# A change to a kernel

A Trainium2 kernel in Tile for eight cores. Each change is traced through the code before it is run; then its result is given, and at the end why.

## The inputs

From the reference program:

~~~python
D_MODEL = 2048
BATCH = 1
SEQ = 512
DEPTH = 1
N_MIXERS = 2
N_HEADS = 16
HEAD_DIM = 128
N_KV_GROUPS = 4
HEADS_PER_GROUP = N_HEADS // N_KV_GROUPS
CMP_BLOCK = 32
CMP_STRIDE = 16
CMP_HIDDEN = 2 * HEAD_DIM
SEL_BLOCK = 64
SEL_TOPK = 16
WINDOW = 512
Q_BLOCK = 128
N_GATES = 3
KV_WIDTH = N_KV_GROUPS * HEAD_DIM
NSA_IN_COLS = N_HEADS * HEAD_DIM + 6 * KV_WIDTH + N_GATES * N_HEADS
REL_BUCKETS = 32
REL_MAX_DIST = 128
SSM_GROUP = 16
SSM_GROUPS = D_MODEL // SSM_GROUP
SSM_STATE = 64
D_FF = ((8 * D_MODEL + 2) // 3 + 255) // 256 * 256
N_NSA_LAYERS = (DEPTH + N_MIXERS - 1) // N_MIXERS
N_S5_LAYERS = DEPTH // N_MIXERS
RMS_EPS = 1e-6
NEG_INF = -1e30
FORCE_SCORE = 1e9
kernel_name = "nsa_s5_interleaved_hybrid"
~~~

The reference program's inputs, by name, type and shape, before any split over the cores:

~~~text
x: bfloat16 [1, 512, 2048]
rel_bias: bfloat16 [32, 16]
mix_norm_g: bfloat16 [1, 2048]
ffn_norm_g: bfloat16 [1, 2048]
final_norm_g: bfloat16 [2048]
nsa_w_in: bfloat16 [1, 2048, 5168]
nsa_w_out: bfloat16 [1, 2048, 2048]
cmp_pos_k: bfloat16 [1, 32, 128]
cmp_w1_k: bfloat16 [1, 4096, 256]
cmp_w2_k: bfloat16 [1, 256, 128]
cmp_pos_v: bfloat16 [1, 32, 128]
cmp_w1_v: bfloat16 [1, 4096, 256]
cmp_w2_v: bfloat16 [1, 256, 128]
s5_A_re: bfloat16 [0, 128, 64]
s5_A_im: bfloat16 [0, 128, 64]
s5_log_dt: bfloat16 [0, 128]
s5_B_re: bfloat16 [0, 128, 64, 16]
s5_B_im: bfloat16 [0, 128, 64, 16]
s5_C_re: bfloat16 [0, 128, 16, 64]
s5_C_im: bfloat16 [0, 128, 16, 64]
s5_D: bfloat16 [0, 2048]
s5_w_glu: bfloat16 [0, 2048, 4096]
ffn_w_in: bfloat16 [1, 2048, 11264]
ffn_w_out: bfloat16 [1, 5632, 2048]
~~~

## The kernel

This version passes the check below.

~~~python
import math
import numpy as np
from concourse import mybir
import concourse.bass as bass
BF = mybir.dt.bfloat16
FH = mybir.dt.float16
F32 = mybir.dt.float32
I32 = mybir.dt.int32
AF = mybir.ActivationFunctionType
ALU = mybir.AluOpType
AX = mybir.AxisListType
ET = mybir.EngineType
D = 2048
EPS = 1e-6
NEG = -1e30
SCALE = 128.0 ** -0.5
GROUPS = [list(range(8))]
HB = ((2, 3), (0, 1))
CH = ((0, 4), (4, 6), (6, 8))
KB = 1024
EXP_SET = "natural_log_exp_and_others"
def input_shard_spec():
    all8 = ("core_a", "core_b", "hbm")
    return {
        "rel_bias": (None, all8),
        "nsa_w_out": (None, None, all8),
        "ffn_w_out": (None, None, all8),
        "ffn_norm_g": (None, all8),
        "final_norm_g": (all8,),
    }
def bucket_onehot():
    t = np.zeros((33, 1024), np.float32)
    for k in range(1024):
        dist = 511 - k
        if dist < 0:
            t[32, k] = NEG
            continue
        if dist < 16:
            b = dist
        else:
            v = np.float32(np.log(np.float32(dist) / np.float32(16))) / np.float32(math.log(8.0)) * np.float32(16)
            b = min(16 + int(v), 31)
        t[b, k] = 1.0
    return t
class Bump:
    def __init__(self, pool, base):
        self.pool, self.at, self.rings = pool, base, {}
    def take(self, shape, dt, bufs=1):
        n = int(np.prod(shape[1:])) * mybir.dt.size(dt)
        n = (n + 31) // 32 * 32
        off = self.at
        self.at += n * bufs
        return off
    def tile(self, shape, dt, name):
        return self.pool.tile(shape, dt, name=name, offset=self.take(shape, dt))
    def ring(self, shape, dt, name, bufs):
        off = self.take(shape, dt, bufs)
        return lambda: self.pool.tile(shape, dt, name=name, tag=name, bufs=bufs, offset=off)
def kernel(tc, ins, outs):
    nc = tc.nc
    with tc.sbuf_pool(name="sb", bufs=1) as S, tc.tile_pool(name="ps", bufs=1, space=bass.MemoryType.PSUM) as PS, \
            tc.tile_pool(name="dr", bufs=1, space=bass.MemoryType.DRAM) as DR:
        with tc.manual_schedule(engines={ET.PE, ET.Activation, ET.DVE, ET.Pool, ET.SP}):
            body(tc, nc, ins, outs[0], S, PS, DR)
def body(tc, nc, ins, out, S, PS, DR):
    V_, T_, A_, G_ = nc.vector, nc.tensor, nc.scalar, nc.gpsimd
    nc.scalar.preload_act_table_set(EXP_SET)
    pid = nc.partition_id()
    grp = pid // 2
    par = pid % 2
    oth = 1 - par
    x = ins["x"][0]
    w_in = ins["nsa_w_in"][0].rearrange("(k p) n -> p k n", p=128)
    f_in = ins["ffn_w_in"][0].rearrange("(k p) n -> p k n", p=128)
    f_out = ins["ffn_w_out"][0]
    def mm_ps():
        return PS.tile([128, 512], F32, name="mm", tag="mm", bufs=3)
    def pt_ps():
        return PS.tile([128, 512], F32, name="pt", tag="pt", bufs=2)
    def o_ps():
        return PS.tile([128, 512], F32, name="ops", tag="ops", bufs=2)
    def sm_ps():
        return PS.tile([128, 512], F32, name="sm", tag="sm", bufs=1)
    P = Bump(S, 0)
    wo = P.tile([128, 16, 256], BF, "wo")
    wf = P.tile([128, 16, 1408], BF, "wf")
    xc = P.tile([128, 4, 256], BF, "xc")
    idf = P.tile([128, 128], F32, "idf")
    idb = P.tile([128, 128], BF, "idb")
    idh = P.tile([128, 128], FH, "idh")
    pairm = P.tile([128, 128], F32, "pairm")
    onesf = P.tile([128, 128], F32, "onesf")
    onesb = P.tile([128, 1], BF, "onesb")
    epst = P.tile([128, 1], F32, "epst")
    g2f = P.tile([128, 2], F32, "g2f")
    g3 = P.tile([128, 256], BF, "g3")
    cpay = P.tile([128, 160], FH, "cpay")
    cg = P.tile([128, 8, 160], FH, "cg")
    opay = [P.tile([128, 2, 256], FH, f"opay{h}") for h in range(2)]
    hpay = [P.tile([128, 258], F32, f"hpay{h}") for h in range(2)]
    hb = [P.tile([128, 2, 256], BF, f"hb{h}") for h in range(2)]
    R2 = [P.tile([128, 256], F32, f"R2{h}") for h in range(2)]
    hq = [P.tile([128, 512], BF, f"hq{h}") for h in range(2)]
    hpb = [t[:].bitcast(BF) for t in hpay]
    B0 = P.at
    B = Bump(S, B0)
    xg = [B.tile([128, 8, 2 * (b - a), 64], FH, f"xg{q}") for q, (a, b) in enumerate(CH)]
    wq = B.tile([128, 16, 256], BF, "wq")
    wc = B.tile([128, 16, 128], BF, "wc")
    wk = B.tile([128, 16, 128], BF, "wk")
    wv = B.tile([128, 16, 128], BF, "wv")
    w1 = B.tile([128, 32, 256], BF, "w1")
    kg = B.tile([128, 8, 512], FH, "kg")
    vg = B.tile([128, 8, 512], FH, "vg")
    xT = [B.tile([128, 2 * (b - a), 512], FH, f"xT{q}") for q, (a, b) in enumerate(CH)]
    E0 = max(B0 + int(82.5 * KB), B.at)
    E = Bump(S, E0)
    strip = E.tile([128, 2, 896], F32, "strip")
    qT = E.tile([128, 2, 512], FH, "qT")
    kcp = [E.tile([128, 32, 16], FH, f"kcp{a}") for a in range(2)]
    w2 = E.tile([128, 2, 128], BF, "w2")
    pos = E.tile([32, 128], BF, "pos")
    posT = E.tile([128, 32], F32, "posT")
    wgc = E.tile([128, 16, 6], BF, "wgc")
    kown = E.tile([128, 512], FH, "kown")
    vown = E.tile([128, 4, 128], FH, "vown")
    koth = E.tile([128, 512], FH, "koth")
    voth = E.tile([128, 4, 128], FH, "voth")
    gt = E.tile([128, 4, 6], F32, "gt")
    rsum = [E.tile([128, 2, 4], F32, f"rsum{b}") for b in range(2)]
    rinv = [E.tile([128, 2, 4], F32, f"rinv{b}") for b in range(2)]
    rowm = E.tile([128, 1], F32, "rowm")
    grow2 = E.tile([2, 128], BF, "grow2")
    E1 = Bump(S, E.at)
    E2 = Bump(S, E.at)
    xt = E1.tile([128, 1024], BF, "xt")
    xa = [E1.tile([128, 4, 128], F32, f"xa{q}") for q in range(2)]
    drs = E1.tile([64, 64], F32, "drs")
    warm = E1.tile([128, 512], BF, "warm")
    junk = E1.tile([128, 2, 512], BF, "junk")
    xp = [E1.tile([128, 2 * (b - a), 64], FH, f"xp{q}") for q, (a, b) in enumerate(CH)]
    ssq = E1.tile([128, 2], F32, "ssq")
    lnr = E1.tile([128, 1], F32, "lnr")
    rst = E1.tile([128, 1], F32, "rst")
    grow = E1.tile([16, 128], BF, "grow")
    g1T = E1.tile([128, 16], F32, "g1T")
    oh = E1.tile([33, 1024], BF, "oh")
    rb = E1.tile([33, 2], BF, "rb")
    usb = E1.tile([2, 1024], BF, "usb")
    sflip = E1.tile([128, 2, 896], BF, "sflip")
    jb = E1.tile([128, 128], BF, "jb")
    wg = E1.tile([128, 16, 48], BF, "wg")
    ud = DR.tile([2, 1024], BF, name="ud")
    SYNC = mybir.DependencyInfo(mybir.DependencyClass.Sync, mybir.DependencyReason.DATA)
    def load(dst, src, after=None, eng=None, **kw):
        d = (eng or nc.sync).dma_start(out=dst, in_=src, **kw)
        if after is not None:
            tc.add_manual_dep(d.ins, after.ins.name, SYNC, reason="load keeps the DMA engines free for an earlier send")
        return d
    for h, eng in ((0, nc.sync), (1, nc.scalar)):
        load(xt[h * 64:(h + 1) * 64, :], x[bass.ds(pid * 64, 64), h * 1024:(h + 1) * 1024], eng=eng)
    load(rb[0:32, :], ins["rel_bias"][:, :], eng=nc.scalar)
    load(wk[:], w_in[:, :, bass.ds(grp * 128 + par * 1024 + 3072, 128)], eng=nc.scalar)
    for nm, cond in (("k", par == 0), ("v", par == 1)):
        load(pos[:], ins["cmp_pos_" + nm][0], cond=cond)
    wqs = w_in[:, :, bass.ds(pid * 256, 256)]
    load(wq[:, 0:4], wqs[:, 0:4], eng=nc.scalar)
    ohd = nc.inline_tensor(bucket_onehot(), name="bucket_onehot")
    load(grow[:], ins["mix_norm_g"][0].rearrange("(k p) -> k p", p=128), eng=nc.gpsimd)
    V_.memset(warm[:], 0.0)
    ps = o_ps()
    for n in range(6):
        T_.matmul(ps[:], lhsT=warm[:, 0:128], rhs=warm[:], start=True, stop=True)
    G_.memset(onesf[:], 1.0)
    G_.dma_start(out=oh[:], in_=ohd[:, :])
    V_.memset(rb[32:33, :], 1.0)
    V_.memset(epst[:], EPS)
    V_.memset(onesb[:], 1.0)
    V_.memset(cpay[:], 0.0)
    G_.affine_select(out=idf[:], in_=onesf[:], compare_op=ALU.is_equal, fill=0.0, base=0, pattern=[[-1, 128]], channel_multiplier=1)
    V_.tensor_copy(idb[:], idf[:])
    V_.tensor_copy(pairm[:], idf[:])
    V_.tensor_tensor(pairm[:, 0:64], pairm[:, 0:64], idf[:, 64:128], op=ALU.add)
    V_.tensor_tensor(pairm[:, 64:128], pairm[:, 64:128], idf[:, 0:64], op=ALU.add)
    V_.tensor_copy(idh[:], idf[:])
    G_.affine_select(out=jb[:], in_=onesf[:], compare_op=ALU.is_equal, fill=0.0, base=-127, pattern=[[1, 128]], channel_multiplier=1)
    G_.affine_select(out=rowm[:], in_=onesf[:, 0:1], compare_op=ALU.is_ge, fill=0.0, base=-31, pattern=[[0, 1]], channel_multiplier=1)
    class Coll:
        def __init__(self, shared, sems):
            self.cm = tc.collective(replica_groups=GROUPS, shared_outs=[t[:] for t in shared], sems=sems)
            self.cc = self.cm.__enter__()
            self.sems = list(self.cc.sems)
        def bcast(self, dst, src, pattern="R p f -> S p R f", sizes=None):
            sem = self.sems.pop(0)
            inc = self.cc.remote_dma_broadcast_einops(dst, src, remote_sem=sem, repeat=pattern, sizes=sizes)
            self.cc.wait_inc(sem, inc, acquire=[dst])
            return self.cc.last_trigger
        def close(self):
            self.cm.__exit__(None, None, None)
    c1 = Coll(xg + [kg, vg, cg], 6)
    A_.activation(junk[:, 0], xt[:, 0:512], AF.Square, accum_out=ssq[:, 0:1])
    V_.tensor_tensor_reduce(out=junk[:, 1], in0=xt[:, 512:1024], in1=xt[:, 512:1024], scale=1.0, scalar=0.0,
                            op0=ALU.mult, op1=ALU.add, accum_out=ssq[:, 1:2])
    gp = sm_ps()[:].bitcast(BF)
    T_.transpose(gp[:, 0:16], grow[:], idb[0:16, 0:16])
    V_.tensor_copy(g1T[:], gp[:, 0:16])
    sp = mm_ps()
    tps = []
    for q in range(2):
        ps = pt_ps()[:].bitcast(BF)[:, 0:512].rearrange("p (m f) -> p m f", m=4)
        tps.append(ps)
        for m in range(4):
            T_.transpose(ps[:, m], xt[:, (4 * q + m) * 128:(4 * q + m + 1) * 128], idb[:])
        if q == 0:
            T_.matmul(sp[:, 0:1], lhsT=pairm[:], rhs=ssq[:, 0:1], start=True, stop=False)
            T_.matmul(sp[:, 0:1], lhsT=pairm[:], rhs=ssq[:, 1:2], start=False, stop=True)
    A_.activation(lnr[:], sp[:, 0:1], AF.Ln, bias=epst[:], scale=1.0 / D)
    A_.activation(rst[:], lnr[:], AF.Exp, scale=-0.5)
    A_.activation(drs[:], idf[0:64, 0:64], AF.Copy, scale=rst[0:64])
    rp = mm_ps()
    T_.matmul(rp[:, 0:64], lhsT=onesf[0:64, :], rhs=drs[:], start=True, stop=True)
    for q in range(2):
        gv = g1T[:].rearrange("p (h m) -> p m h", h=2)[:, 4 * q:4 * q + 4]
        V_.tensor_tensor(xa[q][:].rearrange("p m (h t) -> p m h t", h=2), tps[q].rearrange("p m (h t) -> p m h t", h=2),
                         gv.unsqueeze(3).broadcast_to([128, 4, 2, 64]), op=ALU.mult)
    for q, (a, b) in enumerate(CH):
        txp = V_.tensor_tensor(xp[q][:].rearrange("p (h m) t -> p h m t", h=2),
                               xa[a // 4][:, a % 4:a % 4 + b - a].rearrange("p m (h t) -> p h m t", h=2),
                               rp[:, 0:64].unsqueeze(1).unsqueeze(1).broadcast_to([128, 2, b - a, 64]), op=ALU.mult)
        c1.bcast(xg[q][:], xp[q][:], "R p k t -> S p R k t")
    for i in range(2):
        ups = mm_ps()
        T_.matmul(ups[0:2, :], lhsT=rb[:], rhs=oh[:, i * 512:(i + 1) * 512], start=True, stop=True)
        A_.copy(usb[:, i * 512:(i + 1) * 512], ups[0:2, :])
    A_.dma_start(out=ud[:], in_=usb[:])
    gp = sm_ps()[:].bitcast(BF)
    T_.transpose(gp[:, 0:32], pos[:], idb[0:32, 0:32])
    V_.tensor_copy(posT[:], gp[:, 0:32])
    ps = o_ps()
    for n in range(13):
        T_.matmul(ps[:], lhsT=warm[:, 0:128], rhs=warm[:], start=True, stop=True)
    load(wq[:, 4:8], wqs[:, 4:8], after=txp)
    load(wq[:, 8:16], wqs[:, 8:16])
    load(wg[:], w_in[:, :, 5120:5168])
    uap = ud[:]
    for j in range(2):
        load(sflip[:, j], bass.AP(tensor=uap.tensor, offset=uap.offset + j * 1024, ap=[[1, 128], [1, 896]]))
    ORD = [8 * h + m for a, b in CH for h in range(2) for m in range(a, b)]
    def chunk(k):
        q = [q for q, (a, b) in enumerate(CH) if a <= k % 8 < b][0]
        a, b = CH[q]
        return q, (k // 8) * (b - a) + k % 8 - a
    def X(k):
        q, i = chunk(k)
        return xg[q][:, :, i, :]
    def proj(lhs, ps, fill=None, order=ORD):
        for n, k in enumerate(order):
            T_.matmul(ps[:], lhsT=lhs(k), rhs=X(k), start=n == 0, stop=n == 15)
            if fill and n in fill:
                fill[n]()
    for q in range(len(CH)):
        V_.tensor_copy(xT[q][:].rearrange("p k (r t) -> p k r t", r=8), xg[q][:].rearrange("p r k t -> p k r t"))
    ps = mm_ps()
    proj(lambda k: wk[:, k, :], ps)
    tk = A_.copy(kown[:], ps[:])
    c1.bcast(kg[:], kown[:])
    for n, col in enumerate((pid * 2, pid * 2 + 16 + par * 16, pid * 2 + 32 - par * 16)):
        G_.tensor_copy(wgc[:, :, 2 * n:2 * n + 2], wg[:, :, bass.ds(col, 2)])
    load(wc[:], w_in[:, :, bass.ds(grp * 128 + par * 512 + 2048, 128)], after=tk)
    for nm, cond in (("k", par == 0), ("v", par == 1)):
        load(w1[:], ins["cmp_w1_" + nm][0].rearrange("(l p) n -> p l n", p=128), cond=cond)
        load(w2[:], ins["cmp_w2_" + nm][0].rearrange("(h p) d -> p h d", p=128), cond=cond)
    load(wv[:], w_in[:, :, bass.ds(grp * 128 + par * 1024 + 3584, 128)])
    load(grow2[:], ins["ffn_norm_g"][0].rearrange("(k p) -> k p", p=128))
    load(xc[:], x.rearrange("(t p) d -> p t d", p=128)[:, :, bass.ds(pid * 256, 256)])
    load(wo[:], ins["nsa_w_out"][0].rearrange("(k p) n -> p k n", p=128))
    ps = o_ps()
    proj(lambda k: wq[:, k, 0:128], ps, order=range(16))
    A_.activation(qT[:, 0], ps[:], AF.Copy, scale=SCALE)
    def flip(j):
        for i in range(2):
            fps = pt_ps()
            T_.matmul(fps[:, 0:448], lhsT=jb[:], rhs=sflip[:, j, i * 448:(i + 1) * 448], start=True, stop=True)
            (A_.copy if i else V_.tensor_copy)(strip[:, j, i * 448:(i + 1) * 448], fps[:, 0:448])
    def xtok(k, t):
        q, i = chunk(k)
        return xT[q][:, i, t * 128:(t + 1) * 128]
    flip(0)
    ps = sm_ps()
    for t in range(4):
        for k in range(16):
            T_.matmul(ps[:, 18 - 6 * t:24 - 6 * t], lhsT=xtok(k, t), rhs=wgc[:, k, :], start=k == 0, stop=k == 15)
    V_.tensor_scalar(gt[:].rearrange("p t c -> p (t c)"), ps[:, 0:24], -1.0, 40.0, op0=ALU.mult, op1=ALU.min)
    gates = gt
    def sigmoid_neg(v):
        A_.activation(v, v, AF.Exp)
        A_.activation(v, v, AF.Ln, bias=1.0)
        A_.activation(v, v, AF.Exp, scale=-1.0)
    sigmoid_neg(gt[:])
    V_.tensor_tensor(gt[:, 3, 0:2], gt[:, 3, 0:2], rowm[:].broadcast_to([128, 2]), op=ALU.mult)
    prob_ring = {(j, i, b): E2.take([128, 128 * (i + 1)], FH) for b in range(2) for j in range(2) for i in range(4)}
    s_ring = E2.ring([128, 512], F32, "s", 3)
    nm_ring = E2.ring([128, 1], F32, "nm", 4)
    pT_at = {k: E2.take([128, 128 * (k[1] + 1)], FH) for k in prob_ring}
    dg_ring = E2.ring([128, 128], FH, "dgm", 6)
    hx = E2.tile([128, 2, 31], F32, "hx")
    h2 = E2.tile([128, 2, 31], F32, "h2")
    hgl = E2.tile([128, 2, 31], FH, "hgl")
    kcc = E2.tile([128, 31], FH, "kcc")
    vcc = E2.tile([31, 128], FH, "vcc")
    scs = E2.tile([128, 2, 4, 31], F32, "scs")
    cmx = E2.tile([128, 8], F32, "cmx")
    csum = E2.tile([128, 2, 4], F32, "csum")
    pc = E2.tile([128, 2, 4, 31], F32, "pc")
    pcn = E2.tile([128, 2, 4, 31], FH, "pcn")
    pcT = [E2.tile([31, 2, 256], FH, f"pcT{h}") for h in range(2)]
    kT = [kown, koth]
    VV = [vown, voth]
    prob = {}
    spsum = {}
    def u_S(j, i, b):
        n = 128 * (i + 1)
        ps = spsum[j, i, b] = mm_ps()
        T_.matmul(ps[:, 0:n], lhsT=qT[:, j, i * 128:(i + 1) * 128], rhs=kT[b][:, 0:n], start=True, stop=True)
    def softmax(j, i, b):
        n = 128 * (i + 1)
        ps = spsum[j, i, b]
        s, nm = s_ring(), nm_ring()
        V_.tensor_tensor_reduce(out=s[:, 0:n], in0=ps[:, 0:n], in1=strip[:, j, 384 - 128 * i:512], scale=-1.0,
                                scalar=1e38, op0=ALU.add, op1=ALU.min, accum_out=nm[:])
        p = S.tile([128, n], FH, name=f"p{j}{i}{b}", offset=prob_ring[j, i, b])
        A_.activation(p[:], s[:, 0:n], AF.Exp, bias=nm[:], scale=-1.0, accum_out=rsum[b][:, j, 3 - i:4 - i])
        prob[j, i, b] = p
    def hidden(ht):
        for l in range(32):
            T_.matmul(hps[:, ht, 0:31], lhsT=w1[:, l, ht * 128:(ht + 1) * 128], rhs=kcp[l // 16][:, l // 16:l // 16 + 31, l % 16],
                      start=l == 0, stop=l == 31)
    hps = sm_ps()[:].rearrange("p (a f) -> p a f", a=2)
    chain = []
    def step():
        if chain:
            for f in chain.pop(0):
                f()
    diag, pTs, touched = {}, {}, set()
    def u_diag(j, i, b, eng):
        dg = diag[j, i, b] = dg_ring()
        r = rinv[b][:, j, 3 - i:4 - i]
        V_.reciprocal(r, rsum[b][:, j, 3 - i:4 - i])
        eng.tensor_scalar(dg[:], idh[:], r, gates[:, 3 - i, 2 + 2 * b + j:3 + 2 * b + j], op0=ALU.mult, op1=ALU.mult)
    def u_T(j, i, b):
        pp = pTs[j, i, b] = pt_ps()
        for s in range(i + 1):
            T_.matmul(pp[:, s * 128:(s + 1) * 128], lhsT=prob[j, i, b][:, s * 128:(s + 1) * 128], rhs=diag[j, i, b][:], start=True, stop=True)
    def u_evac(j, i, b, eng):
        pp, n = pTs[j, i, b], 128 * (i + 1)
        pT = pTs[j, i, b] = S.tile([128, n], FH, name=f"pT{j}{i}{b}", offset=pT_at[j, i, b])
        eng(pT[:, 0:n], pp[:, 0:n])
    def u_V(j, i, b):
        h = 1 - i // 2
        at = j * 256 + (i % 2) * 128
        for s in range(i + 1):
            T_.matmul(ops[h][:, at:at + 128], lhsT=VV[b][:, s, :], rhs=pTs[j, i, b][:, s * 128:(s + 1) * 128],
                      start=h not in touched, stop=False, skip_group_check=True)
            touched.add(h)
    tasks = [(j, i, b) for j in range(2) for b in range(2) for i in range(4)]
    evac_eng = []
    dve = act = 0
    for _, i, _ in tasks:
        n = 128 * (i + 1)
        dve += n * 1.05 + 400
        act += n * 0.85 + 300
        if dve + n < act + n:
            evac_eng.append(V_.tensor_copy)
            dve += n * 1.05 + 60
        else:
            evac_eng.append(A_.copy)
            act += n * 0.85 + 50
    def live(t):
        return 0 <= t < 16
    def iteration(t):
        if t == 2:
            V_.tensor_copy(koth[:], kg[:, bass.ds(grp * 2 + oth, 1), :].rearrange("p o f -> p (o f)"))
        for u in range(t, min(t + 3, 16 if t > 6 else 8)):
            if tasks[u] not in spsum:
                u_S(*tasks[u])
        if live(t):
            softmax(*tasks[t])
        if live(t - 2):
            u_diag(*tasks[t - 2], G_ if t - 2 < 13 else V_)
        step()
        step()
        if live(t - 4):
            u_evac(*tasks[t - 4], evac_eng[t - 4])
        step()
        if live(t - 3):
            u_T(*tasks[t - 3])
    def cmp_pay():
        cps = sm_ps()
        for ht in range(2):
            T_.matmul(cps[:, 0:31], lhsT=w2[:, ht, :], rhs=hgl[:, ht, :], start=ht == 0, stop=ht == 1)
        for ht in range(2):
            T_.matmul(cps[0:31, 128:256], lhsT=hgl[:, ht, :], rhs=w2[:, ht, :], start=ht == 0, stop=ht == 1)
        V_.tensor_copy(cpay[:, 0:31], cps[:, 0:31])
        last = V_.tensor_copy(cpay[0:31, 32:160], cps[0:31, 128:256])
        c1.bcast(cg[:], cpay[:])
        load(wf[:, :, 0:256], f_in[:, :, bass.ds(pid * 704, 256)], after=last)
    sa = strip[:]
    sv = scs[:].rearrange("p j i c -> p (j i) c")
    cs_ = []
    def score_mm():
        V_.tensor_copy(kcc[:], cg[:, bass.ds(grp * 2, 1), 0:31].rearrange("p o f -> p (o f)"))
        V_.tensor_copy(vcc[:], cg[0:31, bass.ds(grp * 2 + 1, 1), 32:160].rearrange("p o f -> p (o f)"))
        cs = sm_ps()[:, 0:256].rearrange("p (a f) -> p a f", a=8)
        cs_.append(cs)
        for j in range(2):
            for i in range(4):
                T_.matmul(cs[:, 4 * j + 3 - i, 0:31], lhsT=qT[:, j, i * 128:(i + 1) * 128], rhs=kcc[:], start=True, stop=True)
    def score_add():
        bv = bass.AP(tensor=sa.tensor, offset=sa.offset + 31, ap=[list(sa.ap[0]), [896, 2], [128, 4], [16, 31]])
        V_.tensor_tensor(scs[:], cs_[0][:, :, 0:31].rearrange("p (j i) c -> p j i c", j=2), bv, op=ALU.add)
    cmp_steps = [
        [lambda: V_.tensor_copy(hx[:], hps[:, :, 0:31])],
        [lambda: V_.scalar_tensor_tensor(h2[:], hx[:], 0.044715, hx[:], op0=ALU.mult, op1=ALU.mult),
         lambda: V_.scalar_tensor_tensor(h2[:], h2[:], 1.0, hx[:], op0=ALU.add, op1=ALU.mult)],
        [lambda: V_.tensor_scalar(h2[:], h2[:], -1.5957691216057308, 40.0, op0=ALU.mult, op1=ALU.min)],
        [lambda: A_.activation(h2[:], h2[:], AF.Exp)],
        [lambda: A_.activation(h2[:], h2[:], AF.Ln, bias=1.0)],
        [lambda: A_.activation(h2[:], h2[:], AF.Exp, scale=-1.0)],
        [lambda: V_.tensor_tensor(hgl[:], h2[:], hx[:], op=ALU.mult)],
        [cmp_pay],
    ]
    def cmp_softmax():
        score_mm()
        score_add()
        V_.tensor_reduce(cmx[:], sv, axis=AX.X, op=ALU.max)
        V_.tensor_tensor(sv, sv, cmx[:].unsqueeze(2).broadcast_to([128, 8, 31]), op=ALU.subtract)
        A_.activation(pc[:], scs[:], AF.Exp)
        V_.tensor_reduce(csum[:], pc[:], axis=AX.X, op=ALU.add)
        V_.reciprocal(csum[:], csum[:])
        V_.tensor_tensor(csum[:], csum[:], gates[:, :, 0:2].rearrange("p i j -> p j i"), op=ALU.mult)
        V_.tensor_tensor(pcn[:], pc[:], csum[:].unsqueeze(3).broadcast_to([128, 2, 4, 31]), op=ALU.mult)
    iteration(0)
    flip(1)
    ps = o_ps()
    proj(lambda k: wq[:, k, 128:256], ps, {2 + 3 * n: (lambda t=n + 1: iteration(t)) for n in range(5)})
    A_.activation(qT[:, 1], ps[:], AF.Copy, scale=SCALE)
    ps = o_ps()
    proj(lambda k: wc[:, k, :], ps, {1 + 3 * n: (lambda t=n + 6: iteration(t)) for n in range(5)})
    for a in range(2):
        V_.tensor_tensor(kcp[a][:], ps[:].rearrange("p (c l) -> p c l", l=16),
                         posT[:, 16 * a:16 * a + 16].unsqueeze(1).broadcast_to([128, 32, 16]), op=ALU.add)
    nxt = 11
    for t in range(4):
        ps = o_ps()
        for k in range(16):
            T_.matmul(ps[:, 0:128], lhsT=xtok(ORD[k], t), rhs=wv[:, ORD[k], :], start=k == 0, stop=k == 15)
            if t * 16 + k == 1:
                hidden(0)
                hidden(1)
                chain.extend(cmp_steps)
            if t * 16 + k in (4, 15, 26, 37, 48):
                iteration(nxt)
                nxt += 1
        A_.copy(vown[:, t, :], ps[:, 0:128])
    c1.bcast(vg[:], vown[:].rearrange("p t f -> p (t f)"))
    for t in range(16, 20):
        iteration(t)
    assert not chain
    ops = [o_ps(), o_ps()]
    def cmp_T(h):
        pp = pt_ps()
        for j in range(2):
            for m in range(2):
                T_.matmul(pp[0:31, j * 256 + m * 128:j * 256 + (m + 1) * 128], lhsT=pcn[:, j, 3 - HB[h][m], :], rhs=idh[:], start=True, stop=True)
        (V_.tensor_copy if h else A_.copy)(pcT[h][:].rearrange("p j f -> p (j f)"), pp[0:31, :])
    to = []
    def cmp_V(h):
        for j in range(2):
            T_.matmul(ops[h][:, j * 256:(j + 1) * 256], lhsT=vcc[:], rhs=pcT[h][:, j], start=False, stop=True, skip_group_check=True)
        to.append((V_.tensor_copy if h else A_.copy)(opay[h][:].rearrange("p j f -> p (j f)"), ops[h][:]))
        c2.bcast(og[h][:], opay[h][:], "R p j f -> S p R j f")
    for h in range(2):
        for j in range(2):
            for i in HB[h]:
                u_V(j, i, 0)
    cmp_softmax()
    V_.tensor_copy(voth[:].rearrange("p t f -> p (t f)"), vg[:, bass.ds(grp * 2 + oth, 1), :].rearrange("p o f -> p (o f)"))
    for h in range(2):
        for j in range(2):
            for i in HB[h]:
                u_V(j, i, 1)
    c1.close()
    L = Bump(S, B0)
    og = [L.tile([128, 8, 2, 256], FH, f"og{h}") for h in range(2)]
    L = Bump(S, B0 + 22 * KB)
    pieces = [(0, 1), (2, 3), (4,)]
    ffg = [[L.tile([128, 8, len(p_), 256], BF, f"ffg{h}{n}") for n, p_ in enumerate(pieces)] for h in range(2)]
    ftg = [L.tile([128, 4, 256], BF, f"ftg{h}") for h in range(2)]
    hg = [L.tile([128, 8, 258], F32, f"hg{h}") for h in range(2)]
    assert L.at <= E0, (L.at, E0)
    hgb = [t[:].bitcast(BF) for t in hg]
    c2 = Coll(og + hg + [t for a in ffg for t in a] + ftg, 12)
    cmp_T(0)
    cmp_T(1)
    cmp_V(0)
    cmp_V(1)
    load(wf[:, :, 768:1024], f_in[:, :, bass.ds(pid * 704 + 5632, 256)], after=to[1])
    gp = sm_ps()[:].bitcast(BF)
    T_.transpose(gp[:, 0:2], grow2[:], idb[0:2, 0:2])
    V_.tensor_copy(g2f[:], gp[:, 0:2])
    for h in range(2):
        for ct in range(2):
            ps = mm_ps()
            reg = ps[:, 0:256]
            cs = slice(ct * 256, (ct + 1) * 256)
            for t in range(2):
                T_.matmul(reg[:, t * 128:(t + 1) * 128], lhsT=xc[:, HB[h][t], ct * 128:(ct + 1) * 128], rhs=idb[:],
                          start=t == 0, stop=False, skip_group_check=True)
            for k in range(16):
                T_.matmul(reg, lhsT=wo[:, k, ct * 128:(ct + 1) * 128], rhs=og[h][:, k // 2, k % 2, :], start=False, stop=k == 15,
                          skip_group_check=True)
            A_.activation(hq[h][:, cs], reg, AF.Square)
            V_.tensor_scalar(hpb[h][:, cs], reg, g2f[:, ct:ct + 1], None, op0=ALU.mult)
            A_.copy(hb[h][:, ct], reg)
        st = sm_ps()
        for t in range(2):
            for ct in range(2):
                T_.matmul(st[:, t:t + 1], lhsT=hq[h][:, ct * 256 + t * 128:ct * 256 + (t + 1) * 128], rhs=onesb[:], start=ct == 0, stop=ct == 1)
        th = V_.tensor_copy(hpay[h][:, 256:258], st[:, 0:2])
        c2.bcast(hg[h][:], hpay[h][:])
        if h == 0:
            load(wf[:, :, 256:512], f_in[:, :, bass.ds(pid * 704 + 256, 256)], after=th)
            load(wf[:, :, 1024:1280], f_in[:, :, bass.ds(pid * 704 + 5632 + 256, 256)])
    w3 = S.tile([128, 44, 256], BF, name="w3", offset=B0)
    load(wf[:, :, 512:704], f_in[:, :, bass.ds(pid * 704 + 512, 192)], after=th)
    load(wf[:, :, 1280:1408], f_in[:, :, bass.ds(pid * 704 + 5632 + 512, 128)])
    load(wf[:, :, 704:768], f_in[:, :, bass.ds(pid * 704 + 5632 + 640, 64)])
    load(g3[:], ins["final_norm_g"][:].partition_broadcast(128))
    for R in range(8):
        load(w3[:, R * 5:(R + 1) * 5, :], f_out[R * 704:R * 704 + 640, :].rearrange("(i p) n -> p i n", p=128))
        load(w3[R * 16:(R + 1) * 16, 40:44, :], f_out[R * 704 + 640:(R + 1) * 704, :].rearrange("(p f) n -> p f n", f=4))
    F = Bump(S, E0)
    ta_r = F.ring([128, 256], F32, "ta", 2)
    sa_r = F.ring([128, 256], F32, "sa", 2)
    ub_r = F.ring([128, 256], F32, "ub", 2)
    d2_r = F.ring([128, 2, 128], F32, "d2", 2)
    ss_r = F.ring([128, 2], F32, "ss8", 2)
    ffp = [[F.tile([128, len(p_), 256], BF, f"ffp{h}{n}") for n, p_ in enumerate(pieces)] for h in range(2)]
    fft = [F.tile([64, 256], BF, f"fft{h}") for h in range(2)]
    fpay = [F.tile([128, 129], F32, f"fpay{c}") for c in range(4)]
    fg = [F.tile([128, 8, 129], F32, f"fg{c}") for c in range(4)]
    fs_r = F.ring([128, 1], F32, "fs", 2)
    fj_r = F.ring([128, 256], BF, "fj", 2)
    ot_r = F.ring([128, 8, 256], BF, "ot", 2)
    rs_i, rs_y, rs_a = (F.ring([128, 2], d_, n_, 1) for d_, n_ in ((I32, "rsi"), (F32, "rsy"), (F32, "rsa")))
    assert F.at <= int(207.5 * KB), F.at
    assert max(E1.at, E2.at) <= int(207.5 * KB), (E1.at, E2.at)
    def rsqrt(v):
        i0, y, a = rs_i(), rs_y(), rs_a()
        V_.tensor_scalar(i0[:], v.bitcast(I32), 1, None, op0=ALU.logical_shift_right)
        V_.tensor_scalar(y[:].bitcast(I32), i0[:], -1, 0x5F3759DF, op0=ALU.mult, op1=ALU.add)
        for it in range(3):
            V_.scalar_tensor_tensor(a[:], y[:], -0.5, y[:], op0=ALU.mult, op1=ALU.mult)
            V_.tensor_tensor(a[:], a[:], v, op=ALU.mult)
            V_.scalar_tensor_tensor(y[:] if it < 2 else v, a[:], 1.5, y[:], op0=ALU.add, op1=ALU.mult)
    cnt = [0]
    def ffin(h, col):
        ps = mm_ps() if cnt[0] % 2 else pt_ps()
        cnt[0] += 1
        for k in range(16):
            T_.matmul(ps[:, 0:256], lhsT=wf[:, k, col:col + 128],
                      rhs=hgb[h][:, k // 2, (k % 2) * 256:(k % 2) * 256 + 256], start=k == 0, stop=k == 15)
        return ps
    def stat(h):
        ss8 = ss_r()
        V_.tensor_reduce(ss8[:], hg[h][:, :, 256:258].rearrange("p r t -> p t r"), axis=AX.X, op=ALU.add)
        if h == 0:
            A_.activation(ss8[:], ss8[:], AF.Ln, bias=epst[:], scale=1.0 / D)
            A_.activation(ss8[:], ss8[:], AF.Exp, scale=-0.5)
        else:
            V_.tensor_scalar(ss8[:], ss8[:], 1.0 / D, EPS, op0=ALU.mult, op1=ALU.add)
            rsqrt(ss8[:])
        d2 = d2_r()
        for t in range(2):
            V_.tensor_scalar(d2[:, t], idf[:], ss8[:, t:t + 1], None, op0=ALU.mult)
        return d2
    def stat_mm(h, d2):
        rps = sm_ps()
        T_.matmul(rps[:, 0:256], lhsT=onesf[:], rhs=d2[:].rearrange("p t f -> p (t f)"), start=True, stop=True)
        V_.tensor_copy(R2[h][:], rps[:, 0:256])
    def gate_up(h, pa, pb, rows_b, n, dst):
        ta, sa, ub_ = ta_r(), sa_r(), ub_r()
        V_.tensor_tensor(ta[0:n], pa, R2[h][0:n], op=ALU.mult)
        A_.activation(sa[0:n], ta[0:n], AF.Silu)
        V_.tensor_tensor(ub_[0:n], pb, R2[h][rows_b:rows_b + n], op=ALU.mult)
        V_.tensor_tensor(dst, ub_[0:n], sa[0:n], op=ALU.mult)
    d2 = stat(0)
    for h in range(2):
        for n, p_ in enumerate(pieces):
            for m, i in enumerate(p_):
                pa = ffin(h, i * 128)
                if n == 0 and m == 0:
                    stat_mm(h, d2)
                pb = ffin(h, 768 + i * 128)
                gate_up(h, pa[:, 0:256], pb[:, 0:256], 0, 128, ffp[h][n][:, m])
            c2.bcast(ffg[h][n][:], ffp[h][n][:], "R p j f -> S p R j f")
            if h == 0 and n == 1:
                d2 = stat(1)
        ps = ffin(h, 640)
        gate_up(h, ps[0:64, 0:256], ps[64:128, 0:256], 64, 64, fft[h][:])
        c2.bcast(ftg[h][:], fft[h][:], "R (p f) c -> S (R p) f c", {"f": 4})
    c2.close()
    c3 = Coll(fg, 4)
    nc.scalar.preload_act_table_set(EXP_SET)
    def final(c):
        fs = fs_r()
        V_.tensor_reduce(fs[:], fg[c][:, :, 128], axis=AX.X, op=ALU.add)
        A_.activation(fs[:], fs[:], AF.Ln, bias=epst[:], scale=1.0 / D)
        A_.activation(fs[:], fs[:], AF.Exp, scale=-0.5)
        ot = ot_r()
        tb = HB[c // 2][c % 2]
        fb = fg[c][:].bitcast(BF)
        V_.tensor_scalar(ot[:, 0:5], fb[:, 0:5, 0:256], fs[:], None, op0=ALU.mult)
        A_.activation(ot[:, 5:8], fb[:, 5:8, 0:256], AF.Copy, scale=fs[:])
        nc.sync.dma_start(out=out[0, tb * 128:(tb + 1) * 128, :], in_=ot[:].rearrange("p r f -> p (r f)"))
    for c in range(4):
        h, t = c // 2, c % 2
        tk = slice(t * 128, (t + 1) * 128)
        ps = o_ps()
        for ct in range(2):
            T_.matmul(ps[:, ct * 128:(ct + 1) * 128], lhsT=hb[h][:, ct, tk], rhs=idb[:], start=ct == 0, stop=False, skip_group_check=True)
        for f in range(4):
            T_.matmul(ps[:, 0:256], lhsT=ftg[h][:, f, tk], rhs=w3[:, 40 + f, :], start=False, stop=False, skip_group_check=True)
        for n, p_ in enumerate(pieces):
            for R in range(8):
                for m, i in enumerate(p_):
                    last = n == len(pieces) - 1 and R == 7 and m == len(p_) - 1
                    T_.matmul(ps[:, 0:256], lhsT=ffg[h][n][:, R, m, tk], rhs=w3[:, R * 5 + i, :], start=False, stop=last, skip_group_check=True)
        fj = fj_r()
        A_.activation(fj[:], ps[:, 0:256], AF.Square, accum_out=fpay[c][:, 128:129])
        V_.tensor_tensor(fpay[c][:].bitcast(BF)[:, 0:256], ps[:, 0:256], g3[:], op=ALU.mult)
        c3.bcast(fg[c][:], fpay[c][:])
        if c:
            final(c - 1)
    final(3)
    c3.close()
~~~

## The check

Each version is built for the chip and then run in the instruction-level simulator with its race detector on. The run must end, and the outputs must be finite and agree with the reference within bounds. A version can fail by a data race, a semaphore race, a deadlock, NaN or inf, wrong values, a read of memory that it has not written, or a refusal by the build. The simulator fills memory that was never written with NaN and refuses most reads of bytes that still belong to an earlier tile. Tile gives a tile its slot at its first write; tiles of one tag take their slots in the order in which the code first writes them, while other ready work may be reordered; a deadlock over slots is found when the kernel is built.

## Change 1, to the kernel above

~~~diff
--- before.py
+++ after.py
@@ -267,10 +267,10 @@
     for n, col in enumerate((pid * 2, pid * 2 + 16 + par * 16, pid * 2 + 32 - par * 16)):
         G_.tensor_copy(wgc[:, :, 2 * n:2 * n + 2], wg[:, :, bass.ds(col, 2)])
     load(wc[:], w_in[:, :, bass.ds(grp * 128 + par * 512 + 2048, 128)], after=tk)
+    load(wv[:], w_in[:, :, bass.ds(grp * 128 + par * 1024 + 3584, 128)])
     for nm, cond in (("k", par == 0), ("v", par == 1)):
         load(w1[:], ins["cmp_w1_" + nm][0].rearrange("(l p) n -> p l n", p=128), cond=cond)
         load(w2[:], ins["cmp_w2_" + nm][0].rearrange("(h p) d -> p h d", p=128), cond=cond)
-    load(wv[:], w_in[:, :, bass.ds(grp * 128 + par * 1024 + 3584, 128)])
     load(grow2[:], ins["ffn_norm_g"][0].rearrange("(k p) -> k p", p=128))
     load(xc[:], x.rearrange("(t p) d -> p t d", p=128)[:, :, bass.ds(pid * 256, 256)])
     load(wo[:], ins["nsa_w_out"][0].rearrange("(k p) n -> p k n", p=128))
@@ -285,7 +285,6 @@
     def xtok(k, t):
         q, i = chunk(k)
         return xT[q][:, i, t * 128:(t + 1) * 128]
-    flip(0)
     ps = sm_ps()
     for t in range(4):
         for k in range(16):
@@ -306,8 +305,6 @@
     hx = E2.tile([128, 2, 31], F32, "hx")
     h2 = E2.tile([128, 2, 31], F32, "h2")
     hgl = E2.tile([128, 2, 31], FH, "hgl")
-    kcc = E2.tile([128, 31], FH, "kcc")
-    vcc = E2.tile([31, 128], FH, "vcc")
     scs = E2.tile([128, 2, 4, 31], F32, "scs")
     cmx = E2.tile([128, 8], F32, "cmx")
     csum = E2.tile([128, 2, 4], F32, "csum")
@@ -408,13 +405,11 @@
     sv = scs[:].rearrange("p j i c -> p (j i) c")
     cs_ = []
     def score_mm():
-        V_.tensor_copy(kcc[:], cg[:, bass.ds(grp * 2, 1), 0:31].rearrange("p o f -> p (o f)"))
-        V_.tensor_copy(vcc[:], cg[0:31, bass.ds(grp * 2 + 1, 1), 32:160].rearrange("p o f -> p (o f)"))
         cs = sm_ps()[:, 0:256].rearrange("p (a f) -> p a f", a=8)
         cs_.append(cs)
         for j in range(2):
             for i in range(4):
-                T_.matmul(cs[:, 4 * j + 3 - i, 0:31], lhsT=qT[:, j, i * 128:(i + 1) * 128], rhs=kcc[:], start=True, stop=True)
+                T_.matmul(cs[:, 4 * j + 3 - i, 0:31], lhsT=qT[:, j, i * 128:(i + 1) * 128], rhs=cg[:, bass.ds(grp * 2, 1), 0:31].rearrange("p o f -> p (o f)"), start=True, stop=True)
     def score_add():
         bv = bass.AP(tensor=sa.tensor, offset=sa.offset + 31, ap=[list(sa.ap[0]), [896, 2], [128, 4], [16, 31]])
         V_.tensor_tensor(scs[:], cs_[0][:, :, 0:31].rearrange("p (j i) c -> p j i c", j=2), bv, op=ALU.add)
@@ -439,26 +434,26 @@
         V_.reciprocal(csum[:], csum[:])
         V_.tensor_tensor(csum[:], csum[:], gates[:, :, 0:2].rearrange("p i j -> p j i"), op=ALU.mult)
         V_.tensor_tensor(pcn[:], pc[:], csum[:].unsqueeze(3).broadcast_to([128, 2, 4, 31]), op=ALU.mult)
-    iteration(0)
+    flip(0)
+    ps = o_ps()
+    proj(lambda k: wq[:, k, 128:256], ps, {2 + 3 * n: (lambda t=n: iteration(t)) for n in range(5)})
+    A_.activation(qT[:, 1], ps[:], AF.Copy, scale=SCALE)
     flip(1)
     ps = o_ps()
-    proj(lambda k: wq[:, k, 128:256], ps, {2 + 3 * n: (lambda t=n + 1: iteration(t)) for n in range(5)})
-    A_.activation(qT[:, 1], ps[:], AF.Copy, scale=SCALE)
-    ps = o_ps()
-    proj(lambda k: wc[:, k, :], ps, {1 + 3 * n: (lambda t=n + 6: iteration(t)) for n in range(5)})
+    proj(lambda k: wc[:, k, :], ps, {1 + 3 * n: (lambda t=n + 5: iteration(t)) for n in range(5)})
     for a in range(2):
         V_.tensor_tensor(kcp[a][:], ps[:].rearrange("p (c l) -> p c l", l=16),
                          posT[:, 16 * a:16 * a + 16].unsqueeze(1).broadcast_to([128, 32, 16]), op=ALU.add)
-    nxt = 11
+    nxt = 10
     for t in range(4):
         ps = o_ps()
         for k in range(16):
             T_.matmul(ps[:, 0:128], lhsT=xtok(ORD[k], t), rhs=wv[:, ORD[k], :], start=k == 0, stop=k == 15)
-            if t * 16 + k == 1:
+            if t * 16 + k == 13:
                 hidden(0)
                 hidden(1)
                 chain.extend(cmp_steps)
-            if t * 16 + k in (4, 15, 26, 37, 48):
+            if t * 16 + k in (4, 15, 26, 37, 48, 59):
                 iteration(nxt)
                 nxt += 1
         A_.copy(vown[:, t, :], ps[:, 0:128])
@@ -476,7 +471,7 @@
     to = []
     def cmp_V(h):
         for j in range(2):
-            T_.matmul(ops[h][:, j * 256:(j + 1) * 256], lhsT=vcc[:], rhs=pcT[h][:, j], start=False, stop=True, skip_group_check=True)
+            T_.matmul(ops[h][:, j * 256:(j + 1) * 256], lhsT=cg[0:31, bass.ds(grp * 2 + 1, 1), 32:160].rearrange("p o f -> p (o f)"), rhs=pcT[h][:, j], start=False, stop=True, skip_group_check=True)
         to.append((V_.tensor_copy if h else A_.copy)(opay[h][:].rearrange("p j f -> p (j f)"), ops[h][:]))
         c2.bcast(og[h][:], opay[h][:], "R p j f -> S p R j f")
     for h in range(2):
~~~

### Trace

**Step 1. The hunks.**
- `load(wv[:] ...)` moves ahead of the `w1`/`w2` loads on the SP queue.
- `flip(0)` leaves its place before the gate matmuls. It uses tag `pt`, `sflip`, `jb`, `strip[:,0]`.
- Tiles `kcc` and `vcc` go, so every E2 offset from `scs` on falls.
- `score_mm` gives the matmul `cg[:, bass.ds(grp * 2, 1), 0:31]` as rhs.
- `iteration(0)` goes. `flip(0)` now precedes the second `wq` projection, whose fills run t = 0..4. `flip(1)` follows that projection, and the `wc` fills run t = 5..9.
- `nxt` starts at 10, six in-loop iterations follow, and `hidden` moves from count 1 to 13.
- `cmp_V` takes lhsT from `cg[0:31, bass.ds(grp * 2 + 1, 1), 32:160]`, after `c1.close()`.

**Step 2. Are all iterations still made once?** Fills at 2,5,8,11,14 give t = 0..4. Fills at 1,4,7,10,13 give 5..9. Counts 4,15,26,37,48,59 give 10..15, and `range(16, 20)` gives 16..19. Task 15 is evacuated at t = 19. The count is complete.

**Step 3. Inputs of the iterations.** At t = 0, `u_S` makes tasks 0,1,2, all j = 0, from `qT[:, 0]` and `kown`, both written earlier. `softmax(0)` reads `strip[:, 0]`, written by the `flip(0)` just ahead. At t = 2, `koth` is copied from `kg` before `u_S` of task 4 uses it. At t = 6 the bound is min(9, 8), so no j = 1 task starts. At t = 7, the third fill of the `wc` projection, tasks 8 and 9 read `qT[:, 1]`, written after the previous projection. Task 8's softmax at t = 8 reads `strip[:, 1]`, written by `flip(1)` before that projection. The last trip reads nothing new.

**Step 4. Does `flip(1)` still find its source bytes?** E1 and E2 share a base. In E1 the running sums are: `xt` to 2048, `xa` to 6144, `drs` 6400, `warm` 7424, `junk` 9472, `xp` 11520, three small tiles 11616, `grow` 11872, `g1T` 11936, `oh` 13984, `rb` 14016, `usb` 16064, `sflip` 16064..19648, `jb` 19648..19904, `wg` to 21440.

In E2, the `prob_ring` entries take 4 × 2560 = 10240, `s` runs 10240..16384, `nm` to 16512, `pT_at` 16512..26752, `dgm` to 28288.

`flip(1)` reads `sflip[:, 1]`, bytes 17856..19648, and `jb`. Before it, iterations 0..4 write these: `prob` of tasks 0..4, below 10240; `s` slots, which reach at most 16384; `nm`, 16384..16512; `dgm`, above 26752; and at t = 4 `u_evac` of task 0, bytes 16512..16768. The nearest write ends at 16768, below 17856. `jb` is met first by `pT_at` of b = 0, j = 1 (19072..21632), written from t = 12.

**Step 5. Would whole-tile release of `sflip` block these writes instead?** In the passing code, `iteration(0)` wrote `nm` at 16384, inside `sflip`, before `flip(1)` read `sflip[:, 1]`. A rule holding whole overlapping tiles until release would have stopped that build. Here `pT` of task 0 lies in the same first half as `nm`, whose last reader, `flip(0)`, is earlier. The overlap is of the same kind.

**Step 6. Slots of `pt`, two buffers.** At t = 3 `u_T` of task 0 takes slot A. At t = 4 task 0 is evacuated, then `u_T` of task 1 takes B. Task 1's evacuation belongs to t = 5, so `flip(1)` runs with B held. Its first tile takes A, copied out by `V_.tensor_copy`. Where does the second go?

The evacuation engine for task 1 follows from the sums. After task 0: dve 534.4, act 408.8, so ACT, giving 567.6. Task 1: dve 1203.2, act 1085.2, so ACT again. That evacuation stands on ACT behind `A_.copy` of the second flip tile. If the second tile had to take B by strict rotation, PE would wait on ACT and ACT on PE.

The slot is, however, taken from the tag's free slots at the first write. The first flip tile's only reader, the DVE copy, stands before the second's first matmul and needs nothing later. So A comes free and the second tile takes it. At t = 5 task 1 is evacuated before `u_T` of task 2. No cycle follows under a free pool; this remains the tightest place.

**Step 7. Slots of `mm`, `ops`, `sm`.** At t = 0 three `mm` tiles are made and `softmax(0)` frees one; t = 1 makes task 3. At t = 7 tasks 7, 8, 9 are live, three in all. A projection holds one `ops` slot, and the preceding one is freed by its copy into `qT` or `kcp`. Tag `sm` goes gates, `hps`, `cps`, `cs`; each is read out before the next first write.

**Step 8. `hidden` at count 13.** `kcp` is complete by then. Steps drain three per iteration: t = 11 takes three, t = 12 three, t = 13 two, with `cmp_pay` last. `assert not chain` holds. The `cg` broadcast, at count 37, still precedes that of `vg`, so the six semaphores pop in the same order. Inside the open `ps` group, `hidden` writes the `sm` bank, so its `start` clears no bits of the `ops` bank; the Trainium skill limits that clearing to the output's own bank and quadrants. The two `ht` groups run one after the other.

**Step 9. PE reads of `cg`.** The rhs is 128 partitions × 31 fp16 at an even byte offset; `qT` is fp16 with 128 partitions. The lhsT is 31 partitions × 128 columns from partition 0, against `pcT` of 31 partitions. Both sit in SBUF, which the skill gives TensorE to read. The `bass.ds` offset moves only the free dimension. PE had no register offset before; the skill states no bar to one, and `grp` is an expression already used on DVE, SP and ACT. That stays a small open point.

The bytes: `cpay` is zeroed whole, then `[:, 0:31]` and `[0:31, 32:160]` are filled and broadcast, with `acquire=[dst]` on `cg`. PE reading an acquired buffer directly is what `X(k)` does with `xg`.

**Step 10. `cg` after `c1.close()`.** `cg` lies in P, below B0, so no `og`, `ffg`, `ftg`, `hg` or `w3` covers it, and it is written once. `ffg` is likewise read after `c2.close()`. Values agree, since the removed copies were fp16 to fp16.

**Step 11. Remaining places.** `wv` early only reorders independent loads. E2 shrinks, and the shifted tiles begin past 28288, beyond E1.

**Step 12. Weighing.** No certain fault was met. The riskiest new access is `flip(1)` reading `sflip[:, 1]` amid E2 writes, closed by `offset=pT_at[j, i, b]`, which puts task 0 at 16512..16768. The remaining doubts are a strict rotation of `pt` and the register-offset PE operand. The forecast is a pass.

Verdict before the run: it passes the check (chance of passing: 77 in 100).

### Result

The version deadlocked.

~~~text
concourse.bass_interp.DeadlockException: Deadlock detected!
Tile nm_436 (needed by I-437, InstCustomDveAnt from kernel.py::326) is waiting for a slot of tag 'nm' (without tag= or offset=, a tile's tag is its name) of pool 'sb' (bufs=4); live tiles on the bytes of that tag's free slots: sflip_185.
Tile mm_443 (needed by I-444, InstMatmult from kernel.py::321) is waiting for a slot of tag 'mm' (without tag= or offset=, a tile's tag is its name) of pool 'ps' (bufs=3); all of that tag's slots are held by mm_429, mm_431, mm_433.
If the tiles on a line above must be live at the same time, raise bufs= for their tag or give some of them another tag.
If tiles on the same bytes must be live at the same time, give one of them other bytes, for example with offset= or a larger ring window.
Core 0, ins I-439, InstActivation from kernel.py::329 deadlocked waiting for instruction I-437, InstCustomDveAnt from kernel.py::326 to complete in instruction I-439
Core 0, ins I-447, InstCustomDveAnt from kernel.py::326 deadlocked waiting for instruction I-437, InstCustomDveAnt from kernel.py::326 to start in instruction I-447
Core 0, ins I-449, InstActivation from kernel.py::329 deadlocked waiting for instruction I-447, InstCustomDveAnt from kernel.py::326 to complete in instruction I-449
Core 0, ins I-449, InstActivation from kernel.py::329 deadlocked waiting for instruction I-439, InstActivation from kernel.py::329 to start in instruction I-449
Core 0, ins I-450, InstMatmult from kernel.py::258 deadlocked waiting for instruction I-444, InstMatmult from kernel.py::321 to start in instruction I-450
Core 0, ins I-451, InstMatmult from kernel.py::258 deadlocked waiting for instruction I-450, InstMatmult from kernel.py::258 to start in instruction I-451
Core 0, ins I-452, InstMatmult from kernel.py::258 deadlocked waiting for instruction I-451, InstMatmult from kernel.py::258 to start in instruction I-452
[cut]
~~~

## Trying a fix

Tile nm_436 is the `nm` of `softmax(0)` (I-437). The free `nm` slots, bytes 16384..16512 past the E1/E2 base, lie in sflip_185 (16064..19648), live until `flip(1)` has read it. mm_443, `u_S` of task 3 at t = 1, finds mm_429, mm_431 and mm_433 (tasks 0, 1, 2) holding `mm`; only `softmax(0)` frees one. PE thus stops at I-444, ahead of projection matmul I-450 and of `flip(1)`: a cycle. The passing order ran `flip(1)` on PE before `iteration(1)`. Moving it behind the `wq` projection, with fills t = 0..4, set this off. The message is cut. A repair must put the last `sflip` read before PE needs a fourth `mm` tile. Placing `flip(1)` directly behind `flip(0)` does so without moving any bytes.

~~~diff
--- before.py
+++ after.py
@@ -436,8 +436,8 @@
         V_.tensor_tensor(pcn[:], pc[:], csum[:].unsqueeze(3).broadcast_to([128, 2, 4, 31]), op=ALU.mult)
     flip(0)
+    flip(1)
     ps = o_ps()
     proj(lambda k: wq[:, k, 128:256], ps, {2 + 3 * n: (lambda t=n: iteration(t)) for n in range(5)})
     A_.activation(qT[:, 1], ps[:], AF.Copy, scale=SCALE)
-    flip(1)
     ps = o_ps()
     proj(lambda k: wc[:, k, :], ps, {1 + 3 * n: (lambda t=n + 5: iteration(t)) for n in range(5)})
~~~

Both flips now end before `softmax(0)`, so `sflip` and `jb` are released without any iteration. Four `pt` tiles pass through two slots: the third and the fourth wait only for DVE and ACT copies, none of which needs later PE work. From t = 1 each new `mm` tile needs only the softmax before it. The main risk left is the register-offset `cg` operand on PE, which the deadlock may have hidden; a pass is still likelier. Chance of passing: 80 in 100.

The patched version passed the check.

The run confirms that the deadlock is gone and that no second fault fails the check, `cg` as a PE operand included; the patched version was not run on a chip. The patch cures the fault. It gives up only the later place of `flip(1)`; fills t = 0..4 stay. "each new `mm` tile needs only the softmax before it" is inexact at t = 7, where task 8 needs the slot that `softmax(5)` frees and only task 9 that of `softmax(6)`. "A repair must put the last `sflip` read before PE needs a fourth `mm` tile" is too strict: keeping the E2 tiles that are written before `flip(1)` off the bytes of `sflip` would also remove this wait, as the message suggests.

## Why change 1 failed

The message gives the rule by naming `sflip` as live on the ring's bytes: a tile keeps its whole range until its last accessor, whichever half is still unread. Before the change, `flip(1)` followed `iteration(0)` directly. Its matmuls needed only `pt` slots and no fourth `mm` tile, so they could run while `softmax(0)` waited, and that released `sflip`.

On a chip. The build stops while the instructions are being ordered, so no program exists and nothing reaches a chip.

The trace in hindsight. Step 5 raised the right question and closed it falsely: "A rule holding whole overlapping tiles until release would have stopped that build." It treated a wait as a deadlock. Under that rule the passing build merely holds `softmax(0)` until the `flip(1)` matmuls have run.

Step 4 counted the bytes correctly, but tested `s`, `nm` and `pT` against `sflip[:, 1]` alone, as if half a tile could be released. Step 5 repeats this where it calls `flip(0)` the last reader of the first half.

Step 7 said "`softmax(0)` frees one; t = 1 makes task 3" without asking whether `softmax(0)` could start.

Step 6's worry over `pt` is not what the printed message reports. The patched version moves `flip(1)` ahead of `iteration(0)`, so its run does not test that order. Yet Step 6 is false where it says that the DVE copy of the first flip tile "needs nothing later" and that no cycle follows. That copy stands on DVE behind `softmax(0)`, which waits for the last `sflip` read, and that read is made by the matmul into the second flip tile. That matmul also stands on PE behind `u_T` of task 0, which reads the `prob` that follows from `softmax(0)`, so there would be a second cycle even with enough `mm` slots. Step 12 called the overlap closed by task 0's offset, which leaves out `nm`.

To carry over. When a change delays the last reader of a tile whose bytes a later tile reuses, hold the whole tile live until that reader. Then check whether the reader, or any instruction ahead of it on its in-order queue, waits for the blocked writer, directly or through slots and other queues.
